# A change to a kernel

A Trainium2 kernel in raw Bass. Each change is traced through the code before it is run; then its result is given, and at the end why.

## The inputs

From the reference program:

~~~python
D_MODEL = 1024
BATCH = 1
SEQ = 1024
DEPTH = 1
CHUNK = 64
N_MIXERS = 3
N_HEADS = 16
HEAD_DIM = D_MODEL // N_HEADS
Q_BLOCK = 128
SG_CHUNK = 128
SG_WIDTH = D_MODEL
SG_GROUPS = 8
SG_GROUP_DIM = SG_WIDTH // SG_GROUPS
CONV_WIDTH = 31
D_FF = 4 * D_MODEL
N_A = (DEPTH + 2) // N_MIXERS
N_B = (DEPTH + 1) // N_MIXERS
N_C = DEPTH // N_MIXERS
EPS = 1e-6
D_MIX = D_MODEL
D_POOL = D_MIX // 4
POOL_WINDOWS = (2, 4, 8, 16)
N_POOL_GROUPS = len(POOL_WINDOWS)
POOL_GROUP = D_POOL // N_POOL_GROUPS
D_RWKV = D_MIX - D_POOL
HEAD_SIZE = 64
N_RWKV_HEADS = D_RWKV // HEAD_SIZE
D_DECAY_LORA = 64
D_AAA_LORA = 64
D_GATE_LORA = 128
D_RWKV_IN = 3 * D_RWKV + D_DECAY_LORA + D_AAA_LORA + D_GATE_LORA
D_IN = D_POOL + D_RWKV_IN
N_GROUPS = 4
EXPERTS_PER_GROUP = 8
N_EXPERTS = N_GROUPS * EXPERTS_PER_GROUP
TOP_K = 2
D_EXPERT = D_MODEL // 4
ROW_BLOCK = 128
LN_EPS = 1e-5
LNX_EPS = 64e-5
DEEPNORM_ALPHA = (2.0 * DEPTH) ** 0.25
DEEPNORM_BETA = (8.0 * DEPTH) ** -0.25
def setup_inputs(seed=0):
    out = dict(first_inputs(seed))
    for name, value in second_inputs(seed + 1).items():
        if name != "x":
            out[name + "_2"] = value
    return out
def setup_inputs(seed=0):
    import zlib
    import numpy as np
    out = dict(_drawn_inputs(seed))
    spreads = {}
    factors = {'norm_mix': 4.219,
     'fox_q_norm': 5.695,
     'fox_k_norm': 6.257,
     'a0_2': 4.622,
     'k_k_2': 23.644,
     'k_a_2': 3.193,
     'lnx_b_2': 28.92,
     'ln1_b_2': 3.768,
     'router_group_b_2': 4.998,
     'router_expert_b_2': 7.635,
     'ln2_b_2': 5.52,
     'w_up_2': 4.148,
     'lnx_g_2': 3.401}
    for name, (base, spread) in spreads.items():
        noise = np.random.default_rng([zlib.crc32(name.encode()), seed]).standard_normal(out[name].shape)
        drawn = base * np.exp(spread * noise) if base else spread * noise
        out[name] = __import__('jax').numpy.asarray(drawn.astype(out[name].dtype))
    for name, factor in factors.items():
        out[name] = (out[name] * factor).astype(out[name].dtype)
    return out
~~~

## The kernel

This version passes the check below. Parts that the changes do not touch are left out, as marked.

~~~python
from contextlib import ExitStack
import concourse.bass as bass
from concourse import mybir
F32 = mybir.dt.float32
BF16 = mybir.dt.bfloat16
I32 = mybir.dt.int32
U32 = mybir.dt.uint32
ALU = mybir.AluOpType
ACT = mybir.ActivationFunctionType
AX = mybir.AxisListType
P = 128
S = 1024
D = 1024
TT = S // P
KT = D // P
NB = 512
# ... lines 17 to 22 left out
class Scope:
    def __init__(self, nc, tag):
        self.nc, self.tag, self.stack = nc, tag, ExitStack()
# ... lines 26 to 30 left out
    def sb(self, name, shape, dt=F32):
        return self.stack.enter_context(self.nc.sbuf_tensor(f"{self.tag}_{name}", shape, dt))
    def ps(self, name, shape, dt=F32):
        return self.stack.enter_context(self.nc.psum_tensor(f"{self.tag}_{name}", shape, dt))
    def sem(self, name):
        handle = self.stack.enter_context(self.nc.semaphore(f"{self.tag}_{name}"))
        USED.append(handle)
        return handle
# ... lines 39 to 53 left out
    ident = scope.sb("ident", [P, P])
    ones = scope.sb("ones", [P, P])
    cumul = scope.sb("cumul", [P, P])
# ... lines 57 to 73 left out
        last = nc.tensor.matmul(pmod[:, m:m + 1], lhsT=acc[m // KT][:, (m % KT) * P:(m % KT + 1) * P],
                                rhs=ones[:, 0:1], start=True, stop=True)
# ... lines 76 to 117 left out
        ps = s.ps("ps", [P, 8, NB])
# ... lines 119 to 134 left out
        x_in = [s.sem(f"x_in{t}") for t in range(TT)]
# ... lines 136 to 138 left out
        xn_act, xn_dve, turned, taken_a, taken_v = (s.sem(n) for n in "xn_act xn_dve turned taken_a taken_v".split())
# ... lines 140 to 143 left out
        gain_in, mm, taken, part, squared, summed = (s.sem(n) for n in "gain_in mm taken part squared summed".split())
# ... lines 145 to 207 left out
                def turn(r):
                    half, c = r // KT, r % KT
                    if c == 0:
                        pe.wait_ge(xn_act, 2 * (half + 1))
                        pe.wait_ge(xn_dve, 2 * (half + 1))
                    if r >= TB:
                        pe.wait_ge(taken_v if r % 2 else taken_a, (r - TB) // 2 + 1)
                    for j in range(HT):
                        last = nc.tensor.transpose(ps[:, r % TB, j * P:(j + 1) * P], xn[:, half * HT + j, c * P:(c + 1) * P], ident[:])
                    last.then_inc(turned, 1)
# ... lines 218 to 541 left out
        logits = [s.sb("logits_long", [P, 2, S]), s.sb("logits_short", [P, 2, NB])]
# ... lines 543 to 551 left out
        turn = s.ps("turn", [P, 2, NB])
# ... lines 553 to 557 left out
        turned = [s.sem("turned0"), s.sem("turned1")]
# ... lines 559 to 838 left out
def finish_pass(nc, dve, C, gate, xres, t1, ended, base, copied):
    m1, m5, m6, m7, m2, m4, m3 = (C[:, i, :] for i in range(7))
    done = [0]
# ... lines 842 to 845 left out
    def row(c, t, n, from_step):
        cs = slice(n * NB, (n + 1) * NB)
        dve.wait_ge(ended, from_step)
        scaled = step(nc.vector.tensor_tensor(c, c, gate[:, cs], ALU.mult))
# ... lines 850 to 879 left out
def stage_out_mlp(nc, main, tail, early, w1, w2, w_head, xres, ada_acc, b_ada, cols, modc, gates, ones, ident):
# ... lines 881 to 885 left out
    with Scope(nc, "mlp") as s:
# ... lines 887 to 891 left out
        ps = s.ps("ps", [P, 8, NB])
        w1s = early.rearrange("p (n k c) -> p n k c", n=2, k=KT)
        hT = main[:, :, 2 * D:3 * D]
# ... lines 895 to 924 left out
        mm, gated, added = s.sem("mm"), s.sem("gated"), s.sem("added")
        out_taken, out_part, out_cols, out_tokens = (s.sem(n) for n in "out_taken out_part out_cols out_tokens".split())
        sq_done, var_ok, root, rstd_ok, xn_done, turned, h_taken = (
            s.sem(n) for n in "sq_done var_ok root rstd_ok xn_done turned h_taken".split())
        x_turned, x_taken, head_in = s.sem("x_turned"), s.sem("x_taken"), s.sem("head_in")
        w1_in = [s.sem(f"w1_in{n}") for n in range(2)]
        w2_in = [s.sem(f"w2_in{n}") for n in range(4)]
        up, down, taken, part, squared = s.sem("up"), s.sem("down"), s.sem("taken"), s.sem("part"), s.sem("squared")
# ... lines 933 to 987 left out
        with nc.Block() as block:
# ... lines 989 to 1031 left out
            def _(pe):
# ... lines 1033 to 1115 left out
                def down_product(g, j, name):
# ... lines 1117 to 1121 left out
                    T, S = down_sum[j % 2][0:3], down_sum[j % 2][3]
# ... lines 1123 to 1253 left out
            def _(dve):
                def sums_of(n):
                    A11, A12, A21, A22 = (w1s[:, n % 2, k0:k0 + HK, f * P:(f + 1) * P]
                                          for f, k0 in ((0, 0), (0, HK), (1, 0), (1, HK)))
                    S = [sums[n % 2][:, i, :].rearrange("p (k f) -> p k f", k=HK) for i in range(4)]
# ... lines 1259 to 1309 left out
                def down_sums(g, j, i, x):
                    at = FPAIRS * g + j
                    T, S = down_sum[j % 2][0:3], down_sum[j % 2][3]
# ... lines 1313 to 1463 left out
PAIRS = 6
# ... lines 1465 to 1467 left out
WIN = 64
# ... lines 1469 to 1476 left out
        self.sem, self.names = sem, names.split()
# ... lines 1478 to 1483 left out
        self.up = scope.sb("up", [P, 3, P])
# ... lines 1485 to 1488 left out
def stage_pool(nc, main, tail, early, head_cols, pool_w, inv_count, lora_in, gate, xres, y_dram, ident, pre, A):
    PAD = 16
    LORA, POOLED = (3, 2), (1, 0)
    GROUP_ORDER = LORA + POOLED
    with Scope(nc, "pool") as s:
# ... lines 1494 to 1497 left out
        ps = s.ps("ps", [P, 8, NB])
        ws = early.rearrange("p (n k c) -> p n k c", n=4, k=KT)
        xT = main[:, :, 2 * D:3 * D]
# ... lines 1501 to 1505 left out
        c_in, blank_ready, blanked, pre_in = s.sem("c_in"), s.sem("blank_ready"), s.sem("blanked"), s.sem("pre_in")
        mm, copied, cleared, ended = s.sem("mm"), s.sem("copied"), s.sem("cleared"), s.sem("ended")
        x_turned, x_taken, v, mapped, pooled, scaled, lora, bent = (
# ... lines 1509 to 1511 left out
        with nc.Block() as block:
# ... lines 1513 to 1595 left out
            def _(dve):
                step = [0]
                def done(ins):
                    step[0] += 1
                    ins.then_inc(v, 1)
                    dve.wait_ge(v, step[0])
# ... lines 1602 to 1608 left out
                def pool_sums(half, n):
                    hi = PAD + (half + 1) * NB
                    dve.wait_ge(copied, place(half, n) + 1)
                    src, dst, lag, start = z[:, n, :], acc[:, 0, :], 1, PAD + half * (NB - PAD)
                    for level in range(2 + 2 * n):
# ... lines 1614 to 1618 left out
                        else:
                            done(nc.vector.tensor_tensor(dst[:, lo:hi], src[:, lo:hi], src[:, lo - lag:hi - lag], ALU.add))
                            src, dst, lag = dst, acc[:, (level + 1) % 2, :], 2 * lag
# ... lines 1622 to 1643 left out
def stage_rwkv(nc, ps, main, tail, early, pre, w_rkv, lora_up, ln_rows, lora_in, w_mix, ident):
    UT = 2 * P
    UNITS = PAIRS * WPAIRS
    NW = UT // WIN
# ... lines 1648 to 1650 left out
    with Scope(nc, "rwkv") as s:
        ws, up, par_all, gains, cst, head_of, keep = pre.ws, pre.up, pre.par_all, pre.gains, pre.cst, pre.head_of, pre.keep
        xT, mixT = main[:, :, 2 * D:3 * D], main[:, :, 0:D]
# ... lines 1654 to 1686 left out
        stats = s.sb("stats", [P, 4, 6])
        mv = s.sb("mv", [P, 4, 2])
# ... lines 1689 to 1716 left out
        def rows(e):
# ... lines 1718 to 1738 left out
        with nc.Block() as block:
# ... lines 1740 to 2022 left out
            def _(act):
                def body(q, col, new_pair, prev, win, nxt):
# ... lines 2025 to 2028 left out
                    def copy(steps, dst, src):
                        nc.scalar.copy(dst, src).then_inc(steps.sem, 1)
# ... lines 2031 to 2133 left out
            def _(dve):
                tt, ts, stt = nc.vector.tensor_tensor, nc.vector.tensor_scalar, nc.vector.scalar_tensor_tensor
                copy, rec, put = nc.vector.tensor_copy, nc.vector.reciprocal, nc.vector.copy_predicated
# ... lines 2137 to 2285 left out
                ts(halves, par_all[:], 0.5, None, ALU.mult).then_inc(cleared, 1)
                ts(rest_ka, par_all[:], -0.5, 1.0, ALU.mult, ALU.add).then_inc(cleared, 1)
                tt(rk_all, head_of[:].unsqueeze(1).to_broadcast([P, UNITS, 2]),
                   par_all[:].rearrange("p (u n) -> p u n", n=NPAR)[:, :, R_K:R_K + 1].to_broadcast([P, UNITS, 2]),
                   ALU.mult).then_inc(cleared, 1)
# ... lines 2291 to 2305 stand in the diff
EXPERTS = GROUPS * PER_GROUP
D_EXP = D // 4
LOGITS = GROUPS + EXPERTS
# ... lines 2309 to 2311 left out
ROWS = BLOCKS * P
FAR = 1e30
# ... lines 2314 to 2320 stand in the diff
        self.tok = scope.sb("tok", [P, TT])
        self.row = scope.sb("row", [P, 6, EXPERTS])
# ... lines 2323 to 2327 left out
        self.ei = scope.sb("ei", [P, 2, TT])
        self.pos = scope.sb("pos", [P, 2, TT])
# ... lines 2330 to 2336 stand in the diff
    row, oh, ei, pos = routing.row, routing.oh, routing.ei, routing.pos
    with Scope(nc, "mixr") as s:
        stats = s.sb("stats", [P, 2, 6])
# ... lines 2340 to 2345 stand in the diff
        g4 = s.sb("g4", [P, 3, GROUPS])
        em = s.sb("em", [P, EXPERTS])
        e32 = s.sb("e32", [P, EXPERTS])
        both = s.sb("both", [P, TT, EXPERTS])
# ... lines 2350 to 2353 left out
        c_in, g_in = s.sem("c_in"), s.sem("g_in")
        mm, mm_taken, v, root_ready, rooted, h_ready, h_out = (s.sem(n) for n in
                                                               "mm mm_taken vector_step root_ready rooted h_ready h_out".split())
        turned, taken, logit, lg_taken, both_ready, counted, pos_taken, total = (
            s.sem(n) for n in "turned taken logit lg_taken both_ready counted pos_taken total".split())
# ... lines 2359 to 2364 stand in the diff
            @block.sync
            def _(sp):
# ... lines 2367 to 2374 stand in the diff
                    sp.dma_start(h_dram[t * P:(t + 1) * P, :], hres[:, t, :]).then_inc(h_out, 16)
                sp.wait_ge(h_out, 16 * TT)
                sp.wait_ge(g_in, 32 * AHEAD)
            @block.tensor
            def _(pe):
                def mix(t, n, ks):
                    for k in ks:
                        last = nc.tensor.matmul(ps[:, 2 * (t % 2) + n, :], lhsT=mixT[:, k, t * P:(t + 1) * P], rhs=ws[:, k, n * NB:(n + 1) * NB],
# ... lines 2383 to 2401 stand in the diff
                    pe.wait_ge(both_ready, t + 1)
                    if t:
                        pe.wait_ge(pos_taken, 2 * t)
                    out = ps[:, 7, t * EXPERTS:(t + 1) * EXPERTS]
                    last = nc.tensor.matmul(out, lhsT=cumul[:], rhs=both[:, t, :], start=True, stop=(t == 0))
                    if t:
                        last = nc.tensor.matmul(out, lhsT=ones[:], rhs=sums[:, t, :], start=False, stop=True)
                    if t == TT - 1:
                        last = nc.tensor.matmul(ps[:, 7, TT * EXPERTS:(TT + 1) * EXPERTS], lhsT=ones[:], rhs=sums[:, TT, :],
                                                start=True, stop=True)
                    last.then_inc(counted, 1)
                def first_rows(t):
                    pe.wait_ge(slotted, t + 1)
                    if t >= TT - 2:
                        pe.wait_ge(taken, 2 * TT)
                    for c in range(2):
# ... lines 2418 to 2444 stand in the diff
                    last = nc.tensor.matmul(ps[:, 5, a * EXPERTS:(a + 1) * EXPERTS], lhsT=routing.lane[:, a, :], rhs=acc[:],
# ... lines 2446 to 2448 left out
            def _(act):
                def take(t):
                    act.wait_ge(turned, t + 1)
# ... lines 2452 to 2456 left out
                for t in range(TT):
                    if t:
                        take(t - 1)
                    act.wait_ge(root_ready, t + 1)
                    nc.scalar.activation(mv[:, 2:3], mv[:, 2:3], ACT.Sqrt).then_inc(rooted, 1)
                take(TT - 1)
                act.wait_ge(exp_in, 2)
# ... lines 2464 to 2469 stand in the diff
            @block.vector
            def _(dve):
                step = [0]
                tt, ts, stt, red, ttr = (nc.vector.tensor_tensor, nc.vector.tensor_scalar, nc.vector.scalar_tensor_tensor,
                                         nc.vector.tensor_reduce, nc.vector.tensor_tensor_reduce)
                def done(ins):
                    step[0] += 1
                    ins.then_inc(v, 1)
                    dve.wait_ge(v, step[0])
                def normalise(t):
                    b = 2 * (t % 2)
                    h = hres[:, t, :]
                    dve.wait_ge(mm, t + 1)
# ... lines 2483 to 2489 stand in the diff
                    done(ts(scratch, vals, best, 1000.0, ALU.is_lt, ALU.mult))
                    done(ttr(out=scratch, in0=scratch, in1=iota, scale=1.0, scalar=3e38, op0=ALU.add, op1=ALU.min, accum_out=index))
                    done(ts(onehot, iota, index, None, ALU.is_equal))
                iota_g, iota_e, iota_p = cnt[:, IG:IG + GROUPS], cnt[:, IE:IE + EXPERTS], cnt[:, IOTA:IOTA + P]
                def route(t):
                    dve.wait_ge(logit, t + 1)
                    tt(lg[:, t, :], ps[:, 6, 40 * t:40 * t + LOGITS], br[:], ALU.add).then_inc(lg_taken, 1)
                    dve.wait_ge(lg_taken, t + 1)
                    gl, el = lg[:, t, 0:GROUPS], lg[:, t, GROUPS:]
                    first_max(gl, iota_g, g4[:, 0, :], top[:, t, 0:1], top[:, t, 3:4], g4[:, 1, :])
                    done(ts(gx[:, t, :], gl, top[:, t, 0:1], None, ALU.subtract))
                    by_group = em[:].rearrange("p (g e) -> p g e", g=GROUPS)
                    done(tt(by_group, el.rearrange("p (g e) -> p g e", g=GROUPS),
                            g4[:, 1, :].unsqueeze(2).to_broadcast([P, GROUPS, PER_GROUP]), ALU.mult))
                    done(ts(g4[:, 2, :], g4[:, 1, :], -1.0, FAR, ALU.add, ALU.mult))
                    done(tt(by_group, by_group, g4[:, 2, :].unsqueeze(2).to_broadcast([P, GROUPS, PER_GROUP]), ALU.add))
                    first_max(em[:], iota_e, e32[:], top[:, t, 1:2], ei[:, 0, t:t + 1], oh[:, 0, t, :])
                    done(stt(out=em[:], in0=oh[:, 0, t, :], scalar=-3.0 * FAR, in1=em[:], op0=ALU.mult, op1=ALU.add))
                    first_max(em[:], iota_e, e32[:], top[:, t, 2:3], ei[:, 1, t:t + 1], oh[:, 1, t, :])
                    done(tt(both[:, t, :], oh[:, 0, t, :], oh[:, 1, t, :], ALU.add))
                    tt(sums[:, t + 1, :], sums[:, t, :], both[:, t, :], ALU.add).then_inc(both_ready, 1)
                    done(tt(toh[:, :, t, :], oh[:, :, t, :], tok[:, t:t + 1].unsqueeze(2).to_broadcast([P, 2, EXPERTS]), ALU.mult))
                def find_slot(t):
                    dve.wait_ge(both_ready, TT if t == TT - 1 else t + 1)
                    dve.wait_ge(counted, t + 1)
                    if 0 < t < TT - 1:
                        dve.wait_ge(found, t)
                        if t == 1:
# ... lines 2518 to 2523 stand in the diff
                        dve.wait_ge(pos_taken, 2 * t + c + 1)
                    if t >= 2:
                        dve.wait_ge(found, t - 1)
                    for c in range(2):
                        ts(slot[:, c, t % 2, :], iota_p, pos[:, c, t:t + 1], None, ALU.is_equal).then_inc(slotted_half, 1)
                    dve.wait_ge(slotted_half, 2 * t + 2)
                    dve.sem_inc(slotted, 1)
# ... lines 2531 to 2533 left out
                done(nc.vector.memset(row[:, 2, :], 1.0))
# ... lines 2535 to 2554 stand in the diff
                dve.wait_ge(rows_spread, 1)
# ... lines 2556 to 2562 stand in the diff
    with Scope(nc, "ex") as s:
        QD = D // 4
        idx = s.sb("idx", [P, NW, 4], I32)
        xT = s.sb("xT", [P, 2, D])
        sil = s.sb("sil", [P, 2, D_EXP])
        hid = s.sb("hid", [P, 2, D_EXP])
        hT = s.sb("hT", [P, 2, 2, P])
        y = s.sb("y", [P, 2, D])
        yg = room.rearrange("p (r c) d -> p r c d", c=2)
        mv = s.sb("mv", [P, TT, 4])
# ... lines 2573 to 2579 left out
        cnt, row, blk, soft, gx, in_more, ob = (routing.cnt, routing.row, routing.blk, routing.soft, routing.gx, routing.in_more, routing.ob)
        ps = s.ps("ps", [P, 2 * RING, NB])
        plist, pg, ph, py = (ps[:, 2 * n:2 * n + 2, :] for n in range(4))
# ... lines 2583 to 2585 left out
        pipe, more = Ring(), Ring()
        for ring, tag in ((pipe, "p"), (more, "o")):
# ... lines 2588 to 2590 left out
        x_in = [s.sem(f"x_in{n}") for n in range(NW)]
# ... lines 2592 to 2598 left out
        r_in, g_in = s.sem("r_in"), [s.sem(f"g_in{n}") for n in range(RING)]
        weighed, scaled, summed, added, centre, squared, rooted, inverse, shifted, ready, stored = (s.sem(n) for n in (
# ... lines 2601 to 2606 left out
        with nc.Block() as block:
            @block.sync
            def _(sp):
                def load(b, n):
                    sp.dma_start(gu[n], w_gu[b]).then_inc(w_in[n], 16)
                    sp.dma_start(dn[n], w_d[b]).then_inc(w_in[n], 16)
# ... lines 2613 to 2615 left out
                    sp.dma_start(y_rows[b], y[:, n % 2, :]).then_inc(y_out[n % 2], 16)
                for n in range(2):
# ... lines 2618 to 2624 stand in the diff
                    for n in range(NW):
                        store(NW * j + n, n)
# ... lines 2627 to 2643 left out
                for t in range(TT):
                    sp.wait_ge(ready, t + 1)
                    sp.dma_start(out_rows[t * P:(t + 1) * P, :], hres[:, t, :]).then_inc(stored, 16)
                sp.wait_ge(stored, 16 * TT)
            @block.gpsimd
            def _(pool):
                def gather(b, n, index):
                    nc.gpsimd.tensor_copy(idx[:, n, :].unsqueeze(2), tok_of_row[:, :, index]).then_inc(idx_ready, 1)
                    pool.wait_ge(idx_ready, b - NW + 1)
                    pool.sem_inc(gate, 1)
                    for a in range(4):
# ... lines 2655 to 2661 stand in the diff
                                                     ).then_inc(x_in[n], 16)
                pool.wait_ge(place_known, 1)
                for n in range(2 * TT):
                    nc.gpsimd.tensor_scalar(place_of[:, n, :], cnt[:, IOTA:IOTA + P], routing.place[:, n // TT, n % TT:n % TT + 1], None,
                                            ALU.is_equal).then_inc(placed, 1)
                with pool.Fori(1, EXPERTS // NW) as j:
                    for n in range(NW):
                        pool.wait_ge(pipe.x_turned, NW * j + n - NW + 1)
# ... lines 2670 to 2689 left out
                pool.sem_inc(gate, 1)
                pool.wait_ge(dest_known, 1)
                for t in range(TT):
                    if t >= RING:
                        pool.wait_ge(summed, t - RING + 1)
                    for c in range(2):
                        nc.gpsimd.indirect_dma_start(out=yg[:, t % RING, c, :], out_offset=None, in_=y_dram,
                                                     in_offset=bass.IndirectOffsetOnAxis(ap=dest[:, c, t:t + 1], axis=0)
# ... lines 2698 to 2706 stand in the diff
                def turn_h(ring, b, n):
                    for j in range(2):
                        last = nc.tensor.transpose(ph[:, n % 2, j * P:(j + 1) * P], hid[:, n % 2, j * P:(j + 1) * P], ident[:])
                    last.then_inc(ring.h_turned, 1)
# ... lines 2711 to 2716 left out
                FIRST, REST = range(0, 5), range(5, KT)
                def p_up_first(b, n, turn):
                    pe.wait_ge(w_in[n], 32 * turn)
                    pe.wait_ge(pipe.x_turned, b + 1)
                    pe.wait_ge(pipe.hidden, b + 1)
                    up(pipe, b, n, FIRST)
# ... lines 2723 to 2731 left out
                def weigh_rows(t):
# ... lines 2733 to 2735 left out
                    for half in range(2):
                        for c in range(2):
                            last = nc.tensor.matmul(ps[:, 2 * (t % RING) + half, :], lhsT=diag[:, c, t, :],
                                                    rhs=yg[:, t % RING, c, half * NB:(half + 1) * NB], start=(c == 0), stop=(c == 1))
                    last.then_inc(summed, 1)
                pe.sem_inc(pipe.gated, 2)
# ... lines 2742 to 2749 stand in the diff
                        p_up_first(b + 1, (n + 1) % NW, j + 1 + (n + 1) // NW)
                        p_turn_h(b, n)
                        up(pipe, b + 1, (n + 1) % NW, REST)
# ... lines 2753 to 2788 left out
            def _(act):
# ... lines 2790 to 2793 left out
                def p_silu(b, n):
                    act.wait_ge(pipe.gated, b + 3)
                    act.wait_ge(pipe.hidden, b + 1)
                    silu(pipe, b, n)
                def p_take_y(b, n, turn):
                    act.wait_ge(pipe.downed, b + 3)
                    act.wait_ge(y_out[n % 2], 16 * turn)
                    take_y(pipe, b, n)
# ... lines 2802 to 2808 stand in the diff
                        p_silu(b + 1, n + 1)
                        p_take_y(b, n, 2 * j + n // 2 + 1)
# ... lines 2811 to 2823 left out
                for t in range(TT):
# ... lines 2825 to 2827 left out
                    nc.scalar.activation(xT[:, t % 2, :], hres[:, t, :], ACT.Square, bias=mv[:, t, 1:2],
                                         accum_out=mv[:, t, 2:3]).then_inc(squared, 1)
                    act.wait_ge(squared, t + 1)
                    nc.scalar.activation(mv[:, t, 3:4], mv[:, t, 2:3], ACT.Sqrt, bias=eps[:], scale=1.0 / D).then_inc(rooted, 1)
            @block.vector
            def _(dve):
                def turn_x(ring, n):
# ... lines 2835 to 2841 stand in the diff
                    nc.vector.tensor_tensor(hid[:, n % 2, :], pg[:, n % 2, D_EXP:], sil[:, n % 2, :], ALU.mult
                                            ).then_inc(ring.hidden, 1)
                def take_h(ring, b, n):
                    nc.vector.tensor_copy(hT[:, n % 2, :, :].rearrange("p a b -> p (a b)"), ph[:, n % 2, 0:2 * P]
                                          ).then_inc(ring.h_taken, 1)
                def take_y(ring, b, n):
                    nc.vector.tensor_copy(y[:, n % 2, 0:NB], py[:, 0, :]).then_inc(ring.y_taken_v, 1)
                def p_hidden(b, n):
                    dve.wait_ge(pipe.silu, b + 1)
                    dve.wait_ge(pipe.h_turned, b + 1)
                    hidden(pipe, b, n)
# ... lines 2853 to 2868 left out
                def done(ins):
                    steps[0] += 1
                    ins.then_inc(late, 1)
                    dve.wait_ge(late, steps[0])
# ... lines 2873 to 2878 stand in the diff
                        limits.unsqueeze(1).to_broadcast([P, EXPERTS, MAX_MORE]), ALU.is_gt))
                done(red(row[:, 1, :], more_of, AX.X, ALU.add))
                done(nc.vector.tensor_tensor_scan(row[:, 3, :], row[:, 2, :], row[:, 1, :], 0.0, ALU.mult, ALU.add))
                done(tt(row[:, 4, :], row[:, 3, :], row[:, 1, :], ALU.subtract))
# ... lines 2883 to 2894 left out
                done(ts(blk[:, 1], turns[:], 0.5, None, ALU.is_gt))
                done(tt(blk[:, 0], blk[:, 0], blk[:, 1], ALU.mult))
                done(tt(blk[:, 2], blk[:, 0], ei[:], ALU.add))
# ... lines 2898 to 2904 stand in the diff
                done(red(ob[:, 0:OVERFLOW], ble, AX.X, ALU.add))
                done(ts(ob[:, 0:OVERFLOW], ob[:, 0:OVERFLOW], float(EXPERTS - 1), None, ALU.min))
                done(nc.vector.tensor_copy(ob[:, OVERFLOW:], row[:, 3, EXPERTS - 1:]))
                nc.vector.tensor_copy(over[:], ob[0:1, :]).then_inc(over_known, 1)
# ... lines 2909 to 2921 left out
                for t in range(TT):
                    for c in range(2):
                        nc.vector.tensor_scalar(diag[:, c, t, :], ident[:], wgt[:, c, t:t + 1], None, ALU.mult).then_inc(weighed, 1)
                nc.vector.memset(eps[:], LN_EPS).then_inc(scaled, 1)
                dve.sem_inc(pipe.h_taken, 2)
                dve.sem_inc(pipe.y_taken_v, 1)
# ... lines 2928 to 2934 stand in the diff
                        p_turn_x(b + 2, (n + 2) % NW, j + 1 + (n + 2) // NW)
                        p_take_h(b, n)
                        p_hidden(b + 1, n + 1)
# ... lines 2938 to 2982 left out
def first_program(nc, A, scope, xres, f_rows, consts):
    ident, ones, cumul = consts
    main = scope.sb("main", [P, TT, QKV])
# ... lines 2986 to 2992 left out
    with Scope(nc, "h1") as h:
        hT = h.sb("hT", [P, KT, S])
# ... lines 2995 to 2997 left out
    tail = scope.sb("tail", [P, 7 * NB])
# ... lines 2999 to 3003 left out
def second_program(nc, A, scope, main, tail, early, gates, norm, xres, h_dram, y_dram, out_rows, consts):
    ident, ones, cumul = consts
    with Scope(nc, "mixing") as x:
        with Scope(nc, "pre") as p:
            pre = Early(p, norm.rearrange("p t h -> p (t h)")[:, 0:PAIRS * WPAIRS * NPAR])
            stage_pool(nc, main, tail, early, A["head_cols"], A["pool_w"], A["inv_count"], gates, gates[:, 1, :], xres, y_dram, ident, pre, A)
            ps = x.ps("ps", [P, 8, NB])
            stage_rwkv(nc, ps, main, tail, early, pre, A["w_rkv"], A["lora_up"], A["ln1"], gates, A["w_mix"], ident)
        dest = scope.sb("dest", [P, 2, TT], I32)
        wgt = scope.sb("wgt", [P, 2, TT])
# ... lines 3014 to 3026 stand in the diff
def chunks(w, n):
    k, m = w.shape
    return w.reshape(k // P, P, m // n, n).transpose(2, 1, 0, 3)
def layouts_second(np, I):
# ... lines 3031 to 3046 left out
    up = np.zeros((PAIRS, P, 3, P), np.float32)
# ... lines 3048 to 3054 left out
    src, dst = a[:, None] % WIN, a[None, :WIN]
# ... lines 3056 to 3062 left out
    keep = np.broadcast_to((t[:2 * P] % WIN != 0).astype(np.float32), (P, 2 * P))
    return {
        "w_head": chunks(head, P).transpose(1, 0, 2, 3), "head_cols": head_cols, "pool_w": pool_w, "inv_count": inv_count,
# ... lines 3066 to 3075 stand in the diff
        "b_router": np.concatenate([I["router_group_b_2"][0], I["router_expert_b_2"][0]]),
# ... lines 3077 to 3082 stand in the diff
    wi = I["fox_w_in"][0]
    return {
        "x": I["x"][0],
# ... lines 3086 to 3096 left out
def kernel(**inputs):
# ... lines 3098 to 3100 left out
    I = {k: np.asarray(v) for k, v in inputs.items()}
    L = {**layouts_first(np, I), **layouts_second(np, I), **layouts_third(np, I)}
    nc = _bacc.Bacc("TRN2", target_bir_lowering=False, num_devices=1)
    arrays, A = {}, {}
    for name, a in L.items():
        a = np.ascontiguousarray(a)
        arrays[f"in_{name}"] = a
        A[name] = nc.dram_tensor(f"in_{name}", a.shape, mybir.dt.from_np(a.dtype), kind="ExternalInput").ap()
    out = nc.dram_tensor("out_0", (1, S, D), F32, kind="ExternalOutput").ap()
    h_rows = nc.dram_tensor("h_rows", (S, D), F32, kind="Internal").ap()
    f_rows = nc.dram_tensor("f_rows", (HEADS, S), F32, kind="Internal").ap()
    y_rows = nc.dram_tensor("y_rows", (ROWS, D), F32, kind="Internal").ap()
    USED.clear()
    with Scope(nc, "all") as g:
        consts = constants(nc, g)
        xres = g.sb("xres", [P, TT, D])
        main, tail, early, gates, norm = first_program(nc, A, g, xres, f_rows, consts)
# ... lines 3118 to 3121 left out
~~~

## The check

Each version is built for the chip and then run in the instruction-level simulator with its race detector on. The run must end, and the outputs must be finite and agree with the reference within bounds. A version can fail by a data race, a semaphore race, a deadlock, NaN or inf, wrong values, a read of memory that it has not written, or a refusal by the build. The simulator fills memory that was never written with NaN and refuses most reads of bytes that still belong to an earlier tile. The race detector takes semaphore waits and drains, with what follows from them, as order. Queue order serves between TensorE's matmuls and transposes, except in the row-tile case below; on another engine it does not order a compute instruction's write after an earlier compute instruction's read, whatever the distance. It also counts as data races, when nothing orders them, two engines on one PSUM bank and 32-partition quadrant, reads included; two matmuls from different row tiles of one tiling mode into one bank and quadrant; and two Pool instructions in which different Q7 cores both read or both write the same 16 partitions, the cores being counted from each operand's start partition. A wait on an engine's compute instruction covers its earlier compute instructions. Most reads of SBUF or PSUM bytes last written under another tensor's name are refused, padding included.

## Change 1, to the kernel above

~~~diff
--- before.py
+++ after.py
@@ -2291,15 +2291,16 @@
                 dve.wait_ge(cleared, 5)
                 each_unit(dve, body)
                 dve.wait_ge(dve_y.sem, dve_y.at(UNITS - 1, "y_out"))
-def layer_norm_steps(nc, dve, src, stats, mv, g_row, b_row, n, done, root_ready, rooted):
+def layer_norm_steps(nc, dve, src, plain, stats, mv, g_row, b_row, n, done, root_ready, rooted, plain_ready):
     for c in range(2):
         done(nc.vector.bn_stats(stats[:, c, :], src[:, c * NB:(c + 1) * NB]))
     done(nc.vector.bn_aggr(mv[:, 0:2], stats[:].rearrange("p a b -> p (a b)")))
     nc.vector.tensor_scalar(mv[:, 2:3], mv[:, 1:2], LN_EPS, None, ALU.add).then_inc(root_ready, 1)
     dve.wait_ge(rooted, n + 1)
     done(nc.vector.reciprocal(mv[:, 2:3], mv[:, 2:3]))
-    done(nc.vector.tensor_scalar(src, src, mv[:, 0:1], mv[:, 2:3], ALU.subtract, ALU.mult))
-    done(nc.vector.tensor_tensor(src, src, g_row, ALU.mult))
+    nc.vector.tensor_scalar(plain, src, mv[:, 0:1], mv[:, 2:3], ALU.subtract, ALU.mult).then_inc(plain_ready, 1)
+    dve.wait_ge(plain_ready, n + 1)
+    done(nc.vector.tensor_tensor(src, plain, g_row, ALU.mult))
     done(nc.vector.tensor_tensor(src, src, b_row, ALU.add))
 GROUPS = 4
 PER_GROUP = 8
@@ -2314,7 +2315,7 @@
 IOTA = GROUPS + EXPERTS + OVERFLOW + MAX_MORE
 class Routing:
     def __init__(self, scope, lane):
-        self.cnt = scope.sb("cnt", [P, IOTA + P])
+        self.cnt = scope.sb("cnt", [P, IOTA + P + 1])
         self.top = scope.sb("top", [P, TT, 4])
         self.gx = scope.sb("gx", [P, TT, GROUPS])
         self.soft = scope.sb("soft", [P, 4, TT])
@@ -2330,7 +2331,7 @@
         self.quarter = scope.sb("quarter", [P, 1])
         self.lane = lane
 def stage_mix_route(nc, ps, mixT, ws, rows, hres, h_dram, w_router, b_router, counts_in, tok_of_row, routing, w_gu, w_d, gu, dn,
-                    ones, cumul, ident):
+                    w_gu_first, ln_cols, plain, first_slots, first_x, ones, cumul, ident):
     IG, IE, IB, IJ = 0, GROUPS, GROUPS + EXPERTS, GROUPS + EXPERTS + OVERFLOW
     AHEAD = 2
     cnt, top, gx, soft, tok = routing.cnt, routing.top, routing.gx, routing.soft, routing.tok
@@ -2340,6 +2341,9 @@
         mv = s.sb("mv", [P, 3])
         hT = s.sb("hT", [P, 2, KT, P])
         wr = s.sb("wr", [P, KT, LOGITS])
+        wg = s.sb("wg", [P, KT, LOGITS])
+        wb = s.sb("wb", [P, KT, LOGITS])
+        lc = s.sb("lc", [P, 2, KT])
         br = s.sb("br", [P, LOGITS])
         lg = s.sb("lg", [P, TT, LOGITS])
         own = s.sb("own", [P, TT])
@@ -2359,6 +2363,9 @@
         exp_in, exps, slotted, found, tok_ready = (s.sem(n) for n in "exp_in exps slotted found tok_ready".split())
         rows_known, slotted_half, rows_spread = s.sem("rows_known"), s.sem("slotted_half"), s.sem("rows_spread")
         acc = s.sb("acc", [P, EXPERTS])
+        plain_ready, folded, bias_sum, bias_ready = (s.sem(n) for n in "plain_ready folded bias_sum bias_ready".split())
+        picked, first_placed = s.sem("picked"), s.sem("first_placed")
+        left_turned, right_turned = s.sem("left_turned"), s.sem("right_turned")
         def rows_at(t):
             return ps[:, 4, 0:EXPERTS] if t >= TT - 2 else ps[:, 7, (TT + 1) * EXPERTS:(TT + 2) * EXPERTS]
         with nc.Block() as block:
@@ -2367,8 +2374,9 @@
                 sp.dma_start(wr[:], w_router).then_inc(c_in, 16)
                 sp.dma_start(br[:], b_router.partition_broadcast(P)).then_inc(c_in, 16)
                 sp.dma_start(cnt[:], counts_in.partition_broadcast(P)).then_inc(c_in, 16)
+                sp.dma_start(lc[:], ln_cols).then_inc(c_in, 16)
                 for n in range(AHEAD):
-                    sp.dma_start(gu[n], w_gu[n]).then_inc(g_in, 16)
+                    sp.dma_start(gu[n], w_gu[n] if n else w_gu_first).then_inc(g_in, 16)
                     sp.dma_start(dn[n], w_d[n]).then_inc(g_in, 16)
                 for t in range(TT):
                     sp.wait_ge(h_ready, t + 1)
@@ -2383,19 +2391,19 @@
                                                 start=(k == 0), stop=(k == KT - 1))
                     return last
                 def turn(t):
-                    pe.wait_ge(h_ready, t + 1)
+                    pe.wait_ge(plain_ready, t + 1)
                     if t:
                         pe.wait_ge(taken, 2 * t)
                     for k in range(KT):
                         last = nc.tensor.transpose(ps[:, 4 + k // 4, (k % 4) * P:(k % 4 + 1) * P],
-                                                   hres[:, t, k * P:(k + 1) * P], ident[:])
+                                                   plain[:, t % 2, k * P:(k + 1) * P], ident[:])
                     last.then_inc(turned, 1)
                 def logits(t):
                     pe.wait_ge(taken, 2 * t + 2)
                     if t:
                         pe.wait_ge(lg_taken, t)
                     for k in range(KT):
-                        last = nc.tensor.matmul(ps[:, 6, 40 * t:40 * t + LOGITS], lhsT=hT[:, t % 2, k, :], rhs=wr[:, k, :],
+                        last = nc.tensor.matmul(ps[:, 6, 40 * t:40 * t + LOGITS], lhsT=hT[:, t % 2, k, :], rhs=wg[:, k, :],
                                                 start=(k == 0), stop=(k == KT - 1))
                     last.then_inc(logit, 1)
                 def count(t):
@@ -2418,27 +2426,48 @@
                         last = nc.tensor.matmul(rows_at(t), lhsT=slot[:, c, t % 2, :], rhs=toh[:, c, t, :],
                                                 start=(c == 0 and t != TT - 1), stop=(c == 1 and t != TT - 2))
                     last.then_inc(found, 1)
+                def bias_row():
+                    pe.wait_ge(folded, 2)
+                    for k in range(KT):
+                        last = nc.tensor.matmul(ps[:, 7, 0:LOGITS], lhsT=ones[:], rhs=wb[:, k, :], start=(k == 0), stop=(k == KT - 1))
+                    last.then_inc(bias_sum, 1)
+                def pick(t):
+                    pe.wait_ge(h_ready, t + 1)
+                    pe.wait_ge(first_placed, t + 1)
+                    for k in range(KT):
+                        last = nc.tensor.matmul(ps[:, k // 4, (k % 4) * P:(k % 4 + 1) * P], lhsT=hres[:, t, k * P:(k + 1) * P],
+                                                rhs=first_slots[:, t, :], start=(t == 0 and k % 4 == 0), stop=(t == TT - 1 and k % 4 == 3))
+                    last.then_inc(picked, 1)
                 pe.sem_inc(mm, 1)
                 for t in range(1, TT):
                     if t >= 2:
                         pe.wait_ge(mm_taken, t - 1)
-                    mix(t, 0, range(KT))
-                    mix(t, 1, range(0, 4))
-                    turn(t - 1)
-                    mix(t, 1, range(4, KT)).then_inc(mm, 1)
-                    if t == 1:
-                        pe.wait_ge(c_in, 48)
-                    logits(t - 1)
-                    if t >= 3:
-                        first_rows(t - 3)
+                    mix(t, 0, range(0, 2))
                     if t >= 2:
                         count(t - 2)
+                    mix(t, 0, range(2, KT))
+                    if t == 1:
+                        bias_row()
+                    turn(t - 1)
+                    mix(t, 1, range(0, 2))
+                    logits(t - 1)
+                    mix(t, 1, range(2, 5))
+                    if t >= 2:
+                        first_rows(t - 2)
+                    mix(t, 1, range(5, KT)).then_inc(mm, 1)
+                count(TT - 2)
+                pe.wait_ge(mm_taken, TT - 1)
+                pick(0)
+                pick(1)
                 turn(TT - 1)
+                pick(2)
                 logits(TT - 1)
-                first_rows(TT - 3)
-                count(TT - 2)
+                pick(3)
+                first_rows(TT - 2)
+                for t in range(4, TT - 1):
+                    pick(t)
                 count(TT - 1)
-                first_rows(TT - 2)
+                pick(TT - 1)
                 first_rows(TT - 1)
                 pe.wait_ge(rows_known, 1)
                 for a in range(4):
@@ -2464,6 +2493,9 @@
                 nc.scalar.activation(gx[:], gx[:], ACT.Exp).then_inc(exps, 1)
                 nc.scalar.activation(soft[:, 0, :], soft[:, 0, :], ACT.Exp).then_inc(exps, 1)
                 act.wait_ge(exps, 2)
+                act.wait_ge(picked, TT)
+                nc.scalar.copy(first_x[:, 0:NB], ps[:, 0, :]).then_inc(left_turned, 1)
+                act.wait_ge(left_turned, 1)
             @block.gpsimd
             def _(pool):
                 nc.gpsimd.iota(toki[:], pattern=[[4 * P, TT]], base=0, channel_multiplier=4).then_inc(tok_ready, 1)
@@ -2483,7 +2515,10 @@
                     nc.vector.scalar_tensor_tensor(out=h, in0=h, scalar=ALPHA, in1=ps[:, b:b + 2, :].rearrange("p a b -> p (a b)"),
                                                    op0=ALU.mult, op1=ALU.add).then_inc(mm_taken, 1)
                     dve.wait_ge(mm_taken, t + 1)
-                    layer_norm_steps(nc, dve, h, stats, mv, rows[:, 0, :], rows[:, 1, :], t, done, root_ready, rooted)
+                    if t >= 2:
+                        dve.wait_ge(turned, t - 1)
+                    layer_norm_steps(nc, dve, h, plain[:, t % 2, :], stats, mv, rows[:, 0, :], rows[:, 1, :], t, done, root_ready, rooted,
+                                     plain_ready)
                     dve.sem_inc(h_ready, 1)
                 def first_max(vals, iota, scratch, best, index, onehot):
                     done(red(best, vals, AX.X, ALU.max))
@@ -2518,6 +2553,9 @@
                             done(nc.vector.tensor_copy(acc[:], rows_at(t - 1)))
                         else:
                             done(tt(acc[:], acc[:], rows_at(t - 1), ALU.add))
+                    ts(first_slots[:, t, :], cnt[:, IOTA + 1:IOTA + 1 + P], ps[:, 7, t * EXPERTS:t * EXPERTS + 1], both[:, t, 0:1],
+                       ALU.is_equal, ALU.mult).then_inc(first_placed, 1)
+                    dve.wait_ge(first_placed, t + 1)
                     for c in range(2):
                         ttr(out=e32[:], in0=oh[:, c, t, :], in1=ps[:, 7, t * EXPERTS:(t + 1) * EXPERTS], scale=1.0, scalar=-1.0,
                             op0=ALU.mult, op1=ALU.add, accum_out=pos[:, c, t:t + 1]).then_inc(pos_taken, 1)
@@ -2535,20 +2573,24 @@
                 for t in range(TT):
                     normalise(t)
                     if t == 0:
-                        dve.wait_ge(c_in, 48)
+                        dve.wait_ge(c_in, 64)
+                        tt(wb[:], wr[:], lc[:, 1, :].unsqueeze(2).to_broadcast([P, KT, LOGITS]), ALU.mult).then_inc(folded, 1)
+                        tt(wg[:], wr[:], lc[:, 0, :].unsqueeze(2).to_broadcast([P, KT, LOGITS]), ALU.mult).then_inc(folded, 1)
                         done(red(g4[:, 0, :], ident[:].rearrange("p (a j) -> p a j", a=4), AX.X, ALU.add))
                         done(ttr(out=g4[:, 1, :], in0=g4[:, 0, :], in1=iota_g, scale=1.0, scalar=0.0, op0=ALU.mult, op1=ALU.add,
                                  accum_out=routing.quarter[:]))
                         done(nc.vector.tensor_copy(routing.lane.rearrange("p a (b j) -> p a b j", b=4),
                                                    ident[:].rearrange("p (a j) -> p a j", a=4).unsqueeze(2).to_broadcast([P, 4, 4, P // 4])))
-                    if t:
-                        route(t - 1)
-                    if t >= 2:
-                        find_slot(t - 2)
-                route(TT - 1)
+                        dve.wait_ge(bias_sum, 1)
+                        tt(br[:], br[:], ps[:, 7, 0:LOGITS], ALU.add).then_inc(bias_ready, 1)
+                        dve.wait_ge(bias_ready, 1)
+                    else:
+                        find_slot(t - 1)
+                    route(t)
                 tt(soft[:, 0, :], top[:, :, 2], top[:, :, 1], ALU.subtract).then_inc(exp_in, 2)
-                find_slot(TT - 2)
                 find_slot(TT - 1)
+                dve.wait_ge(picked, TT)
+                nc.vector.tensor_copy(first_x[:, NB:D], ps[:, 1, :]).then_inc(right_turned, 1)
                 dve.wait_ge(found, TT)
                 tt(acc[:], acc[:], rows_at(TT - 1), ALU.add).then_inc(rows_known, 1)
                 done(nc.vector.tensor_copy(row[:, 0, :], ps[:, 7, TT * EXPERTS:(TT + 1) * EXPERTS]))
@@ -2556,7 +2598,8 @@
                 done(ts(tok_of_row[:, :, 0:EXPERTS], ps[:, 5, 0:4 * EXPERTS].rearrange("p (a e) -> p a e", a=4), routing.quarter[:],
                         None, ALU.add))
                 dve.wait_ge(exps, 2)
-def stage_experts_combine(nc, h_dram, w_gu, w_d, gu, dn, xg, over, tok_of_row, routing, y_dram, room, rows, diag, hres, dest, wgt, ln_rows,
+                dve.wait_ge(right_turned, 1)
+def stage_experts_combine(nc, h_dram, w_gu, w_d, gu, dn, xg, first_x, over, tok_of_row, routing, y_dram, room, rows, diag, hres, dest, wgt, ln_rows,
                           out_rows, ident):
     NW = 4
     RING = 4
@@ -2618,7 +2661,7 @@
                     sp.dma_start(rows[:, n, :], ln_rows[n].partition_broadcast(P)).then_inc(r_in, 16)
                 for n in range(2):
                     sp.sem_inc(w_in[n], 32)
-                    sp.wait_ge(x_in[n], 64)
+                sp.wait_ge(x_in[1], 64)
                 for n in range(2, NW):
                     load(n, n)
                 with sp.Fori(0, EXPERTS // NW - 1) as j:
@@ -2655,7 +2698,7 @@
                         nc.gpsimd.indirect_dma_start(out=xg[:, n, a * QD:(a + 1) * QD], out_offset=None, in_=h_quarters,
                                                      in_offset=bass.IndirectOffsetOnAxis(ap=idx[:, n, a:a + 1], axis=0)
                                                      ).then_inc(x_in[n], 16)
-                for n in range(NW):
+                for n in range(1, NW):
                     for a in range(4):
                         nc.gpsimd.indirect_dma_start(out=xg[:, n, a * QD:(a + 1) * QD], out_offset=None, in_=h_quarters,
                                                      in_offset=bass.IndirectOffsetOnAxis(ap=tok_of_row[:, a, n:n + 1], axis=0)
@@ -2698,9 +2741,9 @@
                                                      ).then_inc(g_in[t % RING], 16)
             @block.tensor
             def _(pe):
-                def up(ring, b, n, ks):
+                def up(ring, b, n, ks, x=None):
                     for k in ks:
-                        last = nc.tensor.matmul(pg[:, n % 2, :], lhsT=xT[:, n % 2, k * P:(k + 1) * P], rhs=gu[n][:, k, :], start=(k == 0),
+                        last = nc.tensor.matmul(pg[:, n % 2, :], lhsT=(xT[:, n % 2, :] if x is None else x)[:, k * P:(k + 1) * P], rhs=gu[n][:, k, :], start=(k == 0),
                                                 stop=(k == KT - 1))
                     if ks[-1] == KT - 1:
                         last.then_inc(ring.gated, 1)
@@ -2742,8 +2785,7 @@
                 pe.sem_inc(pipe.h_turned, 2)
                 pe.sem_inc(pipe.downed, 2)
                 pe.sem_inc(more.downed, 1)
-                p_up_first(0, 0, 1)
-                up(pipe, 0, 0, REST)
+                up(pipe, 0, 0, range(KT), first_x)
                 with pe.Fori(0, EXPERTS // NW - 1) as j:
                     for n in range(NW):
                         b = NW * j + n
@@ -2802,7 +2844,8 @@
                 act.sem_inc(pipe.y_taken_a, 1)
                 for t in range(TT):
                     nc.scalar.activation(hres[:, t, :], hres[:, t, :], ACT.Identity, scale=ALPHA).then_inc(scaled, 1)
-                p_silu(0, 0)
+                    if t == 4:
+                        p_silu(0, 0)
                 with act.Fori(0, EXPERTS // NW - 1) as j:
                     for n in range(NW):
                         b = NW * j + n
@@ -2835,7 +2878,7 @@
                     nc.vector.transpose(xT[:, n % 2, :].rearrange("p (k t j) -> p t k j", k=KT, t=4),
                                         xg[:, n, :].rearrange("p (t k j) -> p t k j", t=4, k=KT)).then_inc(ring.x_turned, 1)
                 def p_turn_x(b, n, turn):
-                    dve.wait_ge(x_in[n], 64 * turn)
+                    dve.wait_ge(x_in[n], 64 * turn if n else 64 * (turn - 1))
                     dve.wait_ge(pipe.gated, b + 1)
                     turn_x(pipe, n)
                 def hidden(ring, b, n):
@@ -2873,6 +2916,7 @@
                 tt, ts, red, stt = (nc.vector.tensor_tensor, nc.vector.tensor_scalar, nc.vector.tensor_reduce,
                                     nc.vector.scalar_tensor_tensor)
                 dve.sem_inc(pipe.hidden, 2)
+                dve.sem_inc(pipe.x_turned, 1)
                 dve.sem_inc(more.x_turned, 1)
                 limits = cnt[:, GROUPS + EXPERTS + OVERFLOW:GROUPS + EXPERTS + OVERFLOW + MAX_MORE]
                 done(tt(more_of, row[:, 0, :].unsqueeze(2).to_broadcast([P, EXPERTS, MAX_MORE]),
@@ -2898,7 +2942,7 @@
                 dve.wait_ge(place_known, 1)
                 done(stt(out=blk[:, 3], in0=blk[:, 2], scalar=float(P), in1=place[:], op0=ALU.mult, op1=ALU.add))
                 nc.vector.tensor_copy(dest[:], blk[:, 3]).then_inc(dest_known, 1)
-                p_turn_x(0, 0, 1)
+                p_hidden(0, 0)
                 p_turn_x(1, 1, 1)
                 done(tt(ble, row[:, 3, :].unsqueeze(1).to_broadcast([P, OVERFLOW, EXPERTS]),
                         cnt[:, GROUPS + EXPERTS:GROUPS + EXPERTS + OVERFLOW].unsqueeze(2).to_broadcast([P, OVERFLOW, EXPERTS]), ALU.is_le))
@@ -2928,7 +2972,6 @@
                 dve.sem_inc(y_out[0], 16)
                 dve.sem_inc(y_out[1], 16)
                 dve.sem_inc(o_stored, 1)
-                p_hidden(0, 0)
                 with dve.Fori(0, EXPERTS // NW - 1) as j:
                     for n in range(NW):
                         b = NW * j + n
@@ -3014,13 +3057,16 @@
         over = scope.sb("over", [1, OVERFLOW + 1], I32)
         tok_of_row = scope.sb("tok_of_row", [P, 4, BLOCKS], I32)
         routing = Routing(scope, tail[:, 2 * D:2 * D + 4 * P].rearrange("p (a q) -> p a q", a=4))
+        first_x = tail[:, 2 * D + 4 * P:3 * D + 4 * P]
         own = early.rearrange("p (n f d) -> p n f d", n=2, f=2)
         gu = [main[:, :, c:c + NB] for c in (2 * D, 2 * D + NB, D, D + NB)]
         dn = [own[:, 0], own[:, 1], main[:, 0:2, 0:D], main[:, 2:4, 0:D]]
         stage_mix_route(nc, ps, main[:, :, 0:D], main[:, :, D:2 * D], gates, xres, h_dram, A["w_router"], A["b_router"], A["counts"],
-                        tok_of_row, routing, A["w_gu"], A["w_d"], gu, dn, ones, cumul, ident)
+                        tok_of_row, routing, A["w_gu"], A["w_d"], gu, dn, A["w_gu_first"], A["ln1_cols"],
+                        tail[:, 0:2 * D].rearrange("p (n d) -> p n d", n=2), first_x.rearrange("p (t q) -> p t q", t=TT), first_x,
+                        ones, cumul, ident)
     diag = tail[:, 0:2 * D].rearrange("p (c t n) -> p c t n", c=2, t=TT)
-    stage_experts_combine(nc, h_dram, A["w_gu"], A["w_d"], gu, dn, main[:, 4:8, 0:D], over, tok_of_row, routing, y_dram,
+    stage_experts_combine(nc, h_dram, A["w_gu"], A["w_d"], gu, dn, main[:, 4:8, 0:D], first_x, over, tok_of_row, routing, y_dram,
                           main[:, :, 2 * D:3 * D], gates, diag, xres, dest, wgt, A["ln2"], out_rows, ident)
 def col(v):
     return v.reshape(-1, P).T
@@ -3066,10 +3112,12 @@
         "w_rkv": rkv, "lora_up": up, "unit_cols": unit_cols, "window_consts": cst, "head_consts": heads, "scan_keep": keep, "lnx_g": I["lnx_g_2"][0],
         "w_mix": chunks(I["w_out_2"][0], NB), "ln1": np.stack([I["ln1_g_2"][0], I["ln1_b_2"][0]]),
     }
+def chunk_rows(w):
+    return w.reshape(-1, P, w.shape[1]).transpose(1, 0, 2)
 def layouts_third(np, I):
     gu = np.concatenate([I["exp_gate_2"][0], I["exp_up_2"][0]], axis=2)
     counts = np.concatenate([np.arange(GROUPS), np.arange(EXPERTS), np.arange(OVERFLOW), P * np.arange(1, MAX_MORE + 1),
-                             np.arange(P)])
+                             np.arange(P + 1)])
     return {
         "w_router": np.concatenate([I["router_group_2"][0], I["router_expert_2"][0]], axis=1).reshape(KT, P, LOGITS)
         .transpose(1, 0, 2),
@@ -3077,6 +3125,8 @@
         "counts": counts.astype(np.float32),
         "w_gu": gu.reshape(EXPERTS, 4, KT, P // 4, 2 * D_EXP).transpose(0, 1, 3, 2, 4).reshape(EXPERTS, P, KT, 2 * D_EXP),
         "w_d": I["exp_down_2"][0].reshape(EXPERTS, 2, P, D).transpose(0, 2, 1, 3),
+        "w_gu_first": chunk_rows(gu[0]),
+        "ln1_cols": np.stack([col(I["ln1_g_2"][0]), col(I["ln1_b_2"][0])], axis=1),
         "ln2": np.stack([I["ln2_g_2"][0], I["ln2_b_2"][0]]),
     }
 def layouts_first(np, I):
~~~

### Trace

1. The hunks in order:
- `layer_norm_steps`: gains `plain` and `plain_ready`; the normalised rows go to `plain`, then gain and bias go to `src`.
- `Routing.cnt`: one column wider.
- `stage_mix_route`: new SBUF `wg`, `wb`, `lc`; eight new semaphores.
- Sync: `lc` DMA on `c_in`; `gu[0]` comes from `w_gu_first`.
- PE: `turn` reads `plain`; `logits` uses `wg`; new `bias_row` (bank 7) and `pick` (banks 0, 1); mix loop reordered.
- ACT: end copy of bank 0 into `first_x`.
- DVE: `normalise` waits on `turned`; `find_slot` writes `first_slots`; folding and bias at t=0; `find_slot(t-1)` precedes `route(t)`; bank 1 copied to `first_x`.
- Experts: no first gather into slot 0; `up` takes `x`; block 0 runs on `first_x`; `p_silu(0,0)` and `p_hidden(0,0)` move; `x_turned` is credited 1.
- Caller and host: `tail` slices and three layouts.

2. Slices. `tail` is `7 * NB` = 3584 wide. `plain` takes 0:2048, `lane` 2048:2560, `first_x` 2560:3584, so the last slice ends exactly at the tensor's end. All are views of `tail`, so the name stays the same. `counts` now ends in `np.arange(P + 1)`, which gives IOTA+129 values, equal to `cnt`. The scope growth is about 2.3 KiB (two of 8·36·4 = 1152 bytes plus 64); the total cannot be formed from the printed lines.

3. `plain` reuse. Can `normalise(2)` overwrite slot 0 before PE has read it? `if t >= 2: dve.wait_ge(turned, t - 1)` requires turned 1, which is `turn(0)`. For t=7 it requires 6, which is `turn(5)`, the last reader of slot 1. The DVE read of `plain` two tiles earlier is under `done`. PE's read waits `plain_ready, t + 1`. Closed.

4. Folding. Three constant DMAs gave 48; a fourth gives 64, and DVE waits 64. `folded` reaches 2 before `bias_row`, and `logits(0)` follows on the same PE queue, so dropping PE's `c_in` wait leaves `wg` covered. `lc[p,0,k]` is gain k·128+p, matching `wr` in the same (k p) order, and `lc[:,1,:]` is the bias. (plain·g+b)·w equals plain·wg plus the sum of wb, and `ones` spreads that sum to every partition. `br` is rewritten under `bias_ready` before `route(0)`.

5. Bank 7. Does `bias_row` meet `count(0)`? DVE reads columns 0:36 after `bias_sum` 1 and only then reaches `route(0)`, which raises `both_ready`; `count(0)` waits `both_ready` 1. Its `start=True` overwrites columns 0:32, so the old bias does not leak in. In the middle, `find_slot(3)` waits counted 4 and found 3, so PE has finished `first_rows(2)`; the next bank 7 writers are `first_rows(3)` (slotted 4) and `count(4)` (pos_taken 8), both after the DVE reads. The new `first_slots` read of bank 7 precedes those increments and is itself waited through `first_placed`. At t=7 there is no `found` wait at the top, but counted 8 covers everything earlier on PE, and the remaining `first_rows(7)` uses bank 4. Closed.

6. Progress by hand.
- t=0: `normalise(0)` takes mm 1 from `pe.sem_inc(mm, 1)`. PE at t=1 runs two mix parts, `bias_row` (folded 2), `turn(0)` (plain_ready 1), `logits(0)` (taken 2 from ACT's `take(0)`), then mm 2. `route(0)` needs logit 1.
- t=1: DVE `find_slot(0)` needs counted 1: PE at t=2 waits mm_taken 1, then `count(0)` with both_ready 1. `first_rows(0)` needs slotted 1, given by `find_slot(0)`. mm 3 follows.
- t=4 on PE: `count(2)` needs both_ready 3 and pos_taken 4 (`find_slot(1)`); `first_rows(2)` needs slotted 3 from `find_slot(2)`, which DVE runs in its trip 3 after counted 3. No cycle.
- End: `count(6)` needs both_ready 7; `pick(0)`, `pick(1)` need first_placed 2; `turn(7)` needs plain_ready 8 after mm 8. `first_rows(6)` needs slotted 7 and taken 16; `count(7)` needs both_ready 8 and pos_taken 14; `pick(7)` needs first_placed 8, which follows counted 8. `first_rows(7)` comes last. Every waited value has its increment earlier.

7. Accumulators. Does `turn(7)` (banks 4, 5) damage the sum left open by `first_rows(6)`? `turn(7)` precedes it, and nothing printed between `first_rows(6)` and `first_rows(7)` writes bank 4. Picks: k=0 and k=4 at t=0 carry `start`; the PSUM page of the Trainium skill says `first_mm` clears the whole bank and a later matmul overwrites where the bit is clear, so k=1..3 overwrite at t=0 and t≥1 adds. Counts and logits in between use other banks. `pe.wait_ge(mm_taken, TT - 1)` frees banks 0 and 1 from tile 6; tile 7 uses 2 and 3.

8. `first_slots` and `first_x` share bytes. Could a copy overwrite a slot still being read? Both copies wait `picked` 8, after the last PE read; DVE's writes are ordered before ACT's through `first_placed`. ACT reads bank 0 and DVE bank 1, with PE by then in 4 or 5. `left_turned` and `right_turned` finish them inside the stage.

9. Values. `pos` starts its sum at -1.0, so the counts are inclusive; `cnt[:, IOTA + 1:IOTA + 1 + P]` holds 1..128, and `both[:, t, 0:1]` masks to expert 0. Slot q therefore gets position q. Output is x[q, k·128+m] at `first_x[m, k·128+q]`; `chunk_rows` gives w[k·128+p, c], matching it. The old path's lane order with 32-block transposes also puts row a·32+j at column a·32+j, so the row order agrees. Empty slots become zero. The instruction's pointer scalars are both fp32, one in PSUM and one in SBUF; the VectorE page of the Trainium skill asks for a shared dtype and describes pointer scalars in PSUM.

10. Experts. `x_in[0]` first rises in the gather for block 4: 64. DVE at j=0, n=2 calls slot 0 with turn 2, and `64 * (turn - 1)` is 64; at j=6 it is 448, seven gathers. The credit on `x_turned` makes `p_turn_x(1,1,1)` reach 2, as PE's block 1 needs. Block 0's `up` has no wait: `gu[0]` was finished by `sp.wait_ge(g_in, 32 * AHEAD)`, and its PSUM bank is fresh. gated goes to 3, `p_silu(0,0)` passes (hidden is 2), silu is 1, and `p_hidden(0,0)` passes with h_turned 2. PE writes block 1 into `pg[:, 1, :]` only once `x_turned` is 2. ACT does not wait for the DVE instructions behind `p_hidden` there. SP waits only `x_in[1]`, which is gathered. Lines of the overflow ring are left out; no printed line in it waits on `x_in[0]`.

11. The riskiest new access is the `first_x` copy over the live `first_slots`; `wait_ge(picked, TT)` on both engines closes it. The second is bank 7 shared by bias, counts and rows, closed by `both_ready`, `pos_taken` and `slotted`. No fault was found; what remains is unprinted space totals and omitted lines. The forecast is a pass.

Verdict before the run: it passes the check (chance of passing: 84 in 100).

### Result

The version passed the check. It also gave the right result on a Trainium2 chip.

## Why change 1 passed

A near version failed with a semaphore race:

~~~text
SemaphoreRace: Activation (I-27990) waits for semaphore $125 mixr_first_turned >= 1, which can be met by DVE (I-27978) (incremented it to 1) and also by Activation (I-27328) (incremented it to 2): on hardware the wait may pass after either.
~~~

From that version to this one:

~~~diff
--- before.py
+++ after.py
@@ -2365,5 +2365,6 @@
         acc = s.sb("acc", [P, EXPERTS])
         plain_ready, folded, bias_sum, bias_ready = (s.sem(n) for n in "plain_ready folded bias_sum bias_ready".split())
-        picked, first_placed, first_turned = s.sem("picked"), s.sem("first_placed"), s.sem("first_turned")
+        picked, first_placed = s.sem("picked"), s.sem("first_placed")
+        left_turned, right_turned = s.sem("left_turned"), s.sem("right_turned")
         def rows_at(t):
             return ps[:, 4, 0:EXPERTS] if t >= TT - 2 else ps[:, 7, (TT + 1) * EXPERTS:(TT + 2) * EXPERTS]
@@ -2494,6 +2495,6 @@
                 act.wait_ge(exps, 2)
                 act.wait_ge(picked, TT)
-                nc.scalar.copy(first_x[:, 0:NB], ps[:, 0, :]).then_inc(first_turned, 1)
-                act.wait_ge(first_turned, 1)
+                nc.scalar.copy(first_x[:, 0:NB], ps[:, 0, :]).then_inc(left_turned, 1)
+                act.wait_ge(left_turned, 1)
             @block.gpsimd
             def _(pool):
@@ -2590,5 +2591,5 @@
                 find_slot(TT - 1)
                 dve.wait_ge(picked, TT)
-                nc.vector.tensor_copy(first_x[:, NB:D], ps[:, 1, :]).then_inc(first_turned, 1)
+                nc.vector.tensor_copy(first_x[:, NB:D], ps[:, 1, :]).then_inc(right_turned, 1)
                 dve.wait_ge(found, TT)
                 tt(acc[:], acc[:], rows_at(TT - 1), ALU.add).then_inc(rows_known, 1)
@@ -2598,5 +2599,5 @@
                         None, ALU.add))
                 dve.wait_ge(exps, 2)
-                dve.wait_ge(first_turned, 2)
+                dve.wait_ge(right_turned, 1)
 def stage_experts_combine(nc, h_dram, w_gu, w_d, gu, dn, xg, first_x, over, tok_of_row, routing, y_dram, room, rows, diag, hres, dest, wgt, ln_rows,
                           out_rows, ident):
@@ -2661,5 +2662,4 @@
                 for n in range(2):
                     sp.sem_inc(w_in[n], 32)
-                sp.sem_inc(x_in[0], 64)
                 sp.wait_ge(x_in[1], 64)
                 for n in range(2, NW):
@@ -2879,5 +2879,5 @@
                                         xg[:, n, :].rearrange("p (t k j) -> p t k j", t=4, k=KT)).then_inc(ring.x_turned, 1)
                 def p_turn_x(b, n, turn):
-                    dve.wait_ge(x_in[n], 64 * turn)
+                    dve.wait_ge(x_in[n], 64 * turn if n else 64 * (turn - 1))
                     dve.wait_ge(pipe.gated, b + 1)
                     turn_x(pipe, n)
~~~

The easiest place to break was the pair of end copies into `first_x`. ACT copies `ps[:, 0, :]` and DVE copies `ps[:, 1, :]`. Both start after `picked` reaches TT, and no printed line orders one copy against the other.

The version gives each copy its own semaphore: `.then_inc(left_turned, 1)` with `act.wait_ge(left_turned, 1)`, and `.then_inc(right_turned, 1)` with `dve.wait_ge(right_turned, 1)`. Each wait has one producer, so value 1 names exactly that copy.

The near version used `first_turned` for both. In the reported run DVE (I-27978) raised it to 1 and Activation (I-27328) raised it to 2. ACT's `act.wait_ge(first_turned, 1)`, I-27990, could therefore pass on DVE's increment, with ACT's own copy unfinished. DVE's `dve.wait_ge(first_turned, 2)` did need both. The diff also drops SP's credit of 64 on `x_in[0]` and lowers DVE's wait on it by 64 to match; the message does not concern that semaphore.

The deciding rule comes from the message: a wait which different increments can meet, with neither ordered after the other or after the wait, "may pass after either".

The bytes are safe too. `first_slots` shares them, and PE's last read of it precedes `picked` at 8. What the near version would do on a chip is not run.

The trace in hindsight. Steps 7 and 8 decided most: banks 0 and 1 are free after `mm_taken` 7, and both copies wait for `picked` 8. The `x_in[0]` count in step 10 recounts correctly: seven gathers give 448.

Step 8 only says that `left_turned` and `right_turned` "finish them inside the stage". It never asks whether another increment could meet either wait, which is where the near version failed.

Step 9's agreement with the old row order rested partly on left-out lines. The open doubts over space and omitted lines are settled for the build and simulator, and the chip run gave the right result.

To carry over. When two engines each do half of a job and signal completion, check for each wait that every increment it is not meant to cover is ordered after the wait or after the increments it is meant to cover; a wait for 1 on a semaphore that both engines raise, with nothing ordering the two, does not identify its own engine's half.
